# A change to a kernel

A Trainium2 kernel in raw Bass. Each change is traced through the code before it is run; then its result is given, and at the end why.

## The inputs

From the reference program:

~~~python
D_MODEL = 1024
BATCH = 1
SEQ = 256
DEPTH = 2
N_MIXERS = 2
N_CONV_LAYERS = (DEPTH + 1) // 2
N_POOL_LAYERS = DEPTH // 2
CONV_WIDTH = 3
POOL_WINDOWS = (2, 4, 8, 16)
N_POOL_GROUPS = len(POOL_WINDOWS)
POOL_GROUP_W = D_MODEL // N_POOL_GROUPS
N_KEYS = 128
N_EXPERTS = N_KEYS * N_KEYS
PEER_HEADS = 8
PEER_TOPK = 16
D_QUERY = 256
D_HALF = D_QUERY // 2
TOK_CHUNK = 128
N_MOD = 6
EPS = 1e-6
kernel_name = "hybrid_shortconv_pool_peer_adaln"
_drawn_inputs = setup_inputs
def setup_inputs(seed: int = 0) -> dict:
    key = jax.random.key(seed)
    ks = jax.random.split(key, 20)
    D = D_MODEL
    nrm = lambda k, shape, s: jax.random.normal(k, shape, jnp.float32) * s
    inv = D ** -0.5
    return {
        "x": nrm(ks[0], (BATCH, SEQ, D), 1.0),
        "c": nrm(ks[1], (BATCH, D), 1.0),
        "norm1_g": 1.0 + nrm(ks[2], (DEPTH, D), 0.05),
        "norm2_g": 1.0 + nrm(ks[3], (DEPTH, D), 0.05),
        "w_mod": nrm(ks[4], (DEPTH, D, N_MOD * D), 0.5 * inv),
        "b_mod": nrm(ks[5], (DEPTH, N_MOD * D), 0.02),
        "conv_w_in": nrm(ks[6], (N_CONV_LAYERS, D, 3 * D), inv),
        "conv_w": nrm(ks[7], (N_CONV_LAYERS, CONV_WIDTH, D), CONV_WIDTH ** -0.5),
        "conv_w_out": nrm(ks[8], (N_CONV_LAYERS, D, D), inv),
        "pool_w_in": nrm(ks[9], (N_POOL_LAYERS, D, D), inv),
        "pool_w_grp": nrm(ks[10], (N_POOL_LAYERS, N_POOL_GROUPS, POOL_GROUP_W, POOL_GROUP_W), POOL_GROUP_W ** -0.5),
        "pool_scale": 1.0 + nrm(ks[11], (N_POOL_LAYERS, D), 0.1),
        "pool_w_out": nrm(ks[12], (N_POOL_LAYERS, D, D), inv),
        "peer_w_q": nrm(ks[13], (DEPTH, D, PEER_HEADS * D_QUERY), inv),
        "peer_k1": nrm(ks[14], (DEPTH, N_KEYS, D_HALF), D_HALF ** -0.5),
        "peer_k2": nrm(ks[15], (DEPTH, N_KEYS, D_HALF), D_HALF ** -0.5),
        "peer_u": nrm(ks[16], (DEPTH, N_EXPERTS, D), inv),
        "peer_v": nrm(ks[17], (DEPTH, N_EXPERTS, D), 0.5),
        "final_g": 1.0 + nrm(ks[18], (D,), 0.05),
    }
def setup_inputs(seed=0):
    import zlib
    import numpy as np
    out = dict(_drawn_inputs(seed))
    spreads = {}
    factors = {}
    for name, (base, spread) in spreads.items():
        noise = np.random.default_rng([zlib.crc32(name.encode()), seed]).standard_normal(out[name].shape)
        drawn = base * np.exp(spread * noise) if base else spread * noise
        out[name] = __import__('jax').numpy.asarray(drawn.astype(out[name].dtype))
    for name, factor in factors.items():
        out[name] = (out[name] * factor).astype(out[name].dtype)
    return out
~~~

## The kernel

This version passes the check below. Parts that the changes do not touch are left out, as marked.

~~~python
from contextlib import ExitStack
import concourse.bass as bass
from concourse import mybir
F32 = mybir.dt.float32
F32R = mybir.dt.float32r
BF16 = mybir.dt.bfloat16
U32 = mybir.dt.uint32
ALU = mybir.AluOpType
ACT = mybir.ActivationFunctionType
AX_X = mybir.AxisListType.X
P = 128
D = 1024
DC = D // P
T = 256
TC = T // P
LAYERS = 2
NEXT = 5
MODS = 6
HEADS = 8
KEYS = 128
TOPK = 16
HALF = KEYS // 2
EPS = 1e-6
RING = 4
AHEAD = 3
WINDOWS = (16, 8, 4, 2)
PAD = max(WINDOWS)
TAPS = 3
SET = 8
SETS = P // SET
PAIRS = SET // 2
TURN = 76
FIRST_SET = 80
PARTS = 3
CHUNK = 1024
CHUNKS = KEYS * P // CHUNK
WRING = 4
WTILES = 2
GROUPS = KEYS // WTILES
LOWEST = -3.0e38
C_C, C_N1, C_N2 = 0, 8, 24
C_BM = 40
C_CW = C_BM + LAYERS * MODS * DC
C_PS = C_CW + TAPS * DC
C_FG = C_PS + DC
C_IOTA = C_FG + DC
C_EYE = C_IOTA + P
C_CNT = C_EYE + P
SMALL = C_CNT + len(WINDOWS) * PAD
HEAD = [(1, 0, 1), (1, 1, 1), (1, 2, 2), (1, 4, 2), (1, 6, 2), (0, 0, 2), (0, 2, 2), (0, 4, 2), (0, 6, 1), (0, 7, 1)]
STREAM = [[("conv_in", 24), ("conv_out", 8), ("query", 16), ("up", KEYS), ("down", KEYS)],
          [("pool_in", 8), ("pool_group", 4), ("pool_out", 8), ("query", 16), ("up", KEYS), ("down", KEYS)]]
def places():
    at, n = {}, 0
    for layer, runs in enumerate(STREAM):
        for name, tiles in runs:
            at[layer, name] = n
            n += tiles
    return at, n
class Steps:
    def __init__(self, eng, sem):
        self.eng, self.sem, self.n = eng, sem, 0
    def did(self, ins):
        ins.then_inc(self.sem, 1)
        self.n += 1
        return self.n
    def need(self, value):
        self.eng.wait_ge(self.sem, value)
    def link(self, ins):
        self.need(self.did(ins))
def program(nc, small, x_in, k_t, w_mod, conv_in, conv_out, query, up, down, pool_in, pool_group, pool_out,
            x_spill, out):
    AT, TILES = places()
# ... lines 74 to 78 left out
    with ExitStack() as ctx:
        def sb(name, shape, dt):
            return ctx.enter_context(nc.sbuf_tensor(name, shape, dt))
        def sem(name):
            return ctx.enter_context(nc.semaphore(name))
        A = sb("acts", [P, KEYS * T], F32)
# ... lines 85 to 87 left out
        mov_h = sb("mov_h", [P, DC, T], F32R)
        mov_l = sb("mov_l", [P, DC, T], F32R)
        sm = sb("sm", [P, SMALL], F32)
# ... lines 91 to 105 left out
        table = [nc.dram_tensor(f"table{n}", (P * KEYS * P, 1), F32, kind="Internal").ap() for n in range(LAYERS)]
# ... lines 107 to 112 left out
        def part(a, n):
            return A[:, a:a + n]
        X = part(0, DC * T).rearrange("p (c t) -> p c t", c=DC)
# ... lines 116 to 131 left out
        Z = part(B0 + 2560, DC * T).rearrange("p (c t) -> p c t", c=DC)
        UP = part(B0 + 4864, DC * (PAD + T)).rearrange("p (c t) -> p c t", c=DC)
        W1 = part(B0 + 7168, 2 * (PAD + T)).rearrange("p (c t) -> p c t", c=2)
        W2 = part(B0 + 7936, 2 * (PAD + T)).rearrange("p (c t) -> p c t", c=2)
        WS = part(B0 + 8704, 2 * PAD).rearrange("p (c t) -> p c t", c=2)
        ROWS = TC * HEADS
        E = part(B0, TC * D).rearrange("p (tc n) -> p tc n", tc=TC)
        B1 = TURN * T
        Q = part(B1, 2 * HEADS * T).rearrange("p (n t) -> p n t", n=2 * HEADS)
        S = part(B1 + 4096, ROWS * 2 * KEYS)
        EQ = part(B1 + 8192, 2 * 2 * TOPK * TOPK)
        o = B1 + 9216
        SC = part(o, T)
        FL = part(o + 256, T).bitcast(U32)
        IDX = part(o + 512, 2 * T).bitcast(U32)
        AB = part(o + 1024, 4 * TOPK).bitcast(U32)
        EX = part(o + 1088, 2 * T)
        GT1 = part(o + 1600, P)
        PLACE = part(o + 1600 + P, TOPK)
        SUM = part(o + 1856, ROWS)
        RS = part(o + 1872, ROWS)
        twice = part(15616, KEYS).bitcast(BF16).rearrange("p (n two) -> p n two", two=2)
        nothing = hot2[:].rearrange("p a b c d -> p (a b c d)").bitcast(F32)
# ... lines 155 to 159 left out
        def psum(name, n):
            return ctx.enter_context(nc.psum_tensor(name, [P, n, 512], F32))
        ps = psum("ps", 2)
# ... lines 163 to 167 left out
        product = sem("product")
        evac_dve = sem("evac_dve")
# ... lines 170 to 188 left out
        xr_done, mh_done, ml_done = sem("xr_done"), sem("mh_done"), sem("ml_done")
# ... lines 190 to 208 left out
        def tile_row(s):
            return raw[:, s]
        def flat(t):
            return t[:].rearrange("p a b -> p (a b)")
        def turned_back(c):
            b = (ps, acc)[c // 4]
            return b[:, c % 4 // 2, (c % 2) * T:(c % 2 + 1) * T]
        block = ctx.enter_context(nc.Block())
        @block.sync
        def _(sp):
            sp.sem_inc(mtile_used, 2)
            sp.sem_inc(next_used, NEXT)
            sp.dma_start(sm[:], small).then_inc(small_in, 16)
            def load(layer, name, j, s):
                n0 = AT[layer, name]
                static = isinstance(j, int)
                if not static or n0 + j >= RING:
                    sp.wait_ge(low_ready, j + (n0 - RING + 1))
                src = tiles_of[name, layer]
                src = src[j] if static else src[bass.ds(j, 1)].rearrange("a p n -> (a p) n")
                sp.dma_start(tile_row(s), src).then_inc(raw_full[s], 16)
            def load_mod(layer, m, k, t, slot):
                sp.wait_ge(mtile_used, t + 1)
                sp.dma_start(mtile[:, slot], w_mod[layer, k * P:(k + 1) * P, m * D:(m + 1) * D]
                             ).then_inc(mtile_in[slot], 16)
            for n, (m, k, ks) in enumerate(HEAD):
                if n == 2:
# ... lines 236 to 259 left out
            def run(layer, name, tiles, first=0):
                with sp.Fori(0, tiles // RING) as i:
                    for s in range(RING):
                        load(layer, name, i * RING + (first + s), s)
            def clear(layer, at):
                cols = bass.ds(at, CHUNK) if not isinstance(at, int) else slice(at, at + CHUNK)
                sp.dma_start(rows[layer][:, cols], nothing).then_inc(zeroed[layer], 16)
# ... lines 267 to 306 left out
                    def next_mod(i, q):
                        sp.wait_ge(next_used, i * NEXT + (q + 1))
                        w = w_mod[1, :, q * D:(q + 1) * D].rearrange("(k p) n -> k p n", p=P)
                        sp.dma_start(ntile[:, q], w[bass.ds(i, 1)].rearrange("a p n -> (a p) n")
                                     ).then_inc(next_in[q], 16)
# ... lines 312 to 328 left out
        def _(pool):
# ... lines 330 to 334 left out
            def add_gates(layer, p):
                pool.wait_ge(picked, layer * HEADS + p + 1)
                if layer or p:
                    pool.wait_ge(landed, 16 * TOPK * (layer * HEADS + p))
                for k in range(TOPK):
                    col = p * TOPK + k
                    nc.gpsimd.indirect_dma_start(
                        table[layer], bass.IndirectOffsetOnAxis(ap=DEST[:, col:col + 1], axis=0),
                        GT0[:, col:col + 1], None,
                        compute_op=ALU.add if p else ALU.bypass).then_inc(landed, 16)
            def fetch(layer, i, s, free):
                if free is not None:
                    pool.wait_ge(weighed, free)
                n = WTILES * P
                at = i * (WRING * n) + s * n
                cols = bass.ds(at, n) if not isinstance(at, int) else slice(at, at + n)
                nc.gpsimd.dma_start(wt[s], rows[layer][:, cols]).then_inc(wt_in[s], 16)
            for layer in range(LAYERS):
# ... lines 353 to 356 left out
                for s in range(WRING):
                    if s == 1:
                        pool.wait_ge(product, AT[layer, "down"] + RING)
                    fetch(layer, 0, s, layer * GROUPS - WRING + s + 1 if layer else None)
                with pool.Fori(0, GROUPS // WRING - 1) as i:
                    for s in range(WRING):
                        fetch(layer, i + 1, s, i * WRING + (layer * GROUPS + s + 1))
        @block.scalar
        def _(act):
            act.sem_inc(evac_act, 2)
            act.sem_inc(evac_dve, 2)
            def round_tile(n, s):
                act.wait_ge(product, n + 1)
                nc.scalar.activation(flat(high[s]), tile_row(s), ACT.Copy).then_inc(high_ready, 1)
            def arrived(k, s):
                act.wait_ge(raw_full[s], k * 16)
            def ahead(i, n0, s):
                t = s + AHEAD
                arrived(i + (n0 // RING + t // RING + 1), t % RING)
                round_tile(i * RING + (n0 + t), t % RING)
            def load_table(func):
                warm_count[0] += 1
                nc.scalar.activation(warm[:], eps[:], func).then_inc(warmed, 1)
                act.wait_ge(warmed, warm_count[0])
            warm_count = [0]
            def square(c):
                nc.scalar.activation(sq[:, c], X[:, c], ACT.Square).then_inc(sq_done, 1)
            def norm(k):
                if k == 0:
                    act.wait_ge(x_in_s, 16)
                    for c in range(DC):
                        square(c)
                elif k % 2:
                    act.dma_start(x_spill, flat2(X)).then_inc(spilled, 16)
                act.wait_ge(stat_done, k + 1)
                nc.scalar.activation(sd, gp[:, 0, 0:TC], ACT.Sqrt, bias=eps[:, 0:1],
                                     scale=1.0 / D).then_inc(sd_done, 1)
                if k == 4:
                    return
                if k == 0:
                    for n in range(AHEAD):
                        arrived(1, n)
                        nc.scalar.activation(flat(high[n]), tile_row(n), ACT.Copy).then_inc(high_ready, 1)
                shift = mod[:, (3 * (k % 2)) * DC:(3 * (k % 2) + 1) * DC]
                act.wait_ge(mod_taken, (2, 5, 7, 8)[k])
                for c in range(DC):
                    act.wait_ge(xr_done, DC * k + c + 1)
                    nc.scalar.activation(mov_h[:, c], xr[:, c], ACT.Identity,
                                         bias=shift[:, c:c + 1]).then_inc(mh_done, 1)
            def flat2(v):
                return v.rearrange("p c t -> p (c t)")
            def split_z(free, ready):
                for c in range(DC):
                    act.wait_ge(*free(c))
                    act.wait_ge(*ready(c))
                    nc.scalar.activation(mov_h[:, c], Z[:, c], ACT.Copy).then_inc(mh_done, 1)
            def only_round(n0, tiles):
                with act.Fori(0, tiles // RING) as i:
                    for s in range(RING):
                        ahead(i, n0, s)
            def round_and_square(n0, evac0):
                for c in range(DC + 1):
                    if c < DC:
                        ahead(c // RING, n0, c % RING)
                    if c:
                        act.wait_ge(evac_dve, 2 + evac0 + c)
                        nc.scalar.activation(sq[:, c - 1], X[:, c - 1], ACT.Square).then_inc(sq_done, 1)
            act.dma_start(keys, k_t[0]).then_inc(keys_in, 16)
            act.wait_ge(small_in, 16)
            nc.scalar.activation(ctmp[:], sm[:, C_C:C_C + DC], ACT.Exp, scale=-1.0).then_inc(cexp, 1)
            act.wait_ge(const_ready, 2)
            load_table(ACT.Sqrt)
            for layer in range(LAYERS):
                norm_k = 2 * layer
                norm(norm_k)
                if layer == 0:
                    only_round(AT[0, "conv_in"], 24)
                    split_z(lambda c: (freed, c + 1), lambda c: (evac_dve, 2 + 3 * (c + 1)))
                    round_and_square(AT[0, "conv_out"], 24)
                else:
                    only_round(AT[1, "pool_in"], 8)
                    split_z(lambda c: (product, AT[1, "pool_group"] + RING), lambda c: (z_ready, c + 1))
                    only_round(AT[1, "pool_group"], 4)
                    split_z(lambda c: (product, AT[1, "pool_out"] + RING), lambda c: (evac_dve, 2 + 32 + 8 + c // 2 + 1))
                    round_and_square(AT[1, "pool_out"], 44)
                norm(norm_k + 1)
                n0 = AT[layer, "query"]
                load_table(ACT.Gelu)
                with act.Fori(0, 16 // RING) as i:
                    for s in range(RING):
                        ahead(i, n0, s)
                        act.wait_ge(product, i * RING + (n0 + s + 1 + RING))
                        nc.scalar.activation(A[:, bass.ds(i * (RING * T) + (B1 + s * T), T)],
                                             ps[:, s % 2, 0:T], ACT.Copy).then_inc(evac_act, 1)
                act.wait_ge(spilled, 16 * (layer + 1))
                n0 = AT[layer, "up"]
                def gelu(i, first, s):
                    ahead(i, n0 + first, s)
                    act.wait_ge(product, i * RING + (n0 + first + s + 1 + RING))
                    nc.scalar.activation(A[:, bass.ds(i * (RING * T) + (first + s) * T, T)],
                                         ps[:, s % 2, 0:T], ACT.Gelu).then_inc(evac_act, 1)
                def gelus(first, trips):
                    with act.Fori(0, trips) as i:
                        for s in range(RING):
                            gelu(i, first, s)
                for n in range(8):
                    gelu(0, n - n % RING, n % RING)
                    act.wait_ge(score_done, 8 * layer + n + 1)
                    if n == 0:
                        act.wait_ge(gate2_used, DC * (layer + 1))
                    nc.scalar.activation(S[:, n * 512:(n + 1) * 512], gp[:, n % 2, :], ACT.Copy
                                         ).then_inc(score_out, 1)
                exps = {(HEADS + 1) * p + 11: p for p in range(HEADS)}
                for j in range(8, TURN + 2 * HEADS):
                    if j in exps:
                        p = exps[j]
                        act.wait_ge(soft_in, HEADS * layer + p + 1)
                        sc = SC[:, TC * p * TOPK:TC * (p + 1) * TOPK]
                        nc.scalar.activation(sc, sc, ACT.Exp).then_inc(soft_exp, 1)
                        load_table(ACT.Gelu)
                    gelu(0, j - j % RING, j % RING)
                act.wait_ge(turned, layer + 1)
                gelus(TURN + 2 * HEADS, (KEYS - TURN - 2 * HEADS) // RING)
                n0 = AT[layer, "down"]
                def weight(g, s, group):
                    act.wait_ge(weighed, group + (layer * GROUPS + 1))
                    nc.scalar.activation(mov_h[:, s], A[:, bass.ds(g * T, T)] if not isinstance(g, int)
                                         else A[:, g * T:(g + 1) * T], ACT.Copy).then_inc(wh_ready, 1)
                for half in range(2):
                    first = half * HALF
                    act.wait_ge(weighted, (2 * layer + half + 1) * SETS)
                    for s in range(AHEAD):
                        act.wait_ge(product, n0 + first + s + 1 + (RING - 1 - s if half == 0 else 0))
                        weight(first + s, s, (first + s) // WTILES)
                    with act.Fori(0, HALF // RING - 1) as i:
                        for s in range(RING):
                            ahead(i, n0 + first, s)
                            weight(i * RING + (first + s + AHEAD), (s + AHEAD) % RING, i * (RING // WTILES) + (first + s + AHEAD) // WTILES)
                    last = n0 + first + HALF - RING
                    if half == 1:
                        load_table(ACT.Sqrt)
                    ahead(0, last, 0)
                    weight(first + HALF - 1, RING - 1, (first + HALF - 1) // WTILES)
                    if half == 0:
                        for s in range(1, RING):
                            ahead(0, last, s)
                def evac(b):
                    act.wait_ge(acc_done, 3 * layer + b + 1)
                    nc.scalar.activation(E[:, b % 2, (b // 2) * 512:(b // 2 + 1) * 512], acc[:, b, :], ACT.Copy
                                         ).then_inc(acc_out_act, 1)
                def squares(c0):
                    for c in range(c0, c0 + DC // 2):
                        act.wait_ge(x_ready, layer * DC + c + 1)
                        square(c)
                evac(0)
                squares(0)
                if layer == 0:
                    ahead(0, last, 1)
                    ahead(0, last, 2)
                evac(2)
                if layer == 0:
                    ahead(0, last, 3)
                squares(DC // 2)
            norm(4)
        @block.vector
        def _(dve):
            steps = Steps(dve, step)
            did, need, link = steps.did, steps.need, steps.link
            def turn(v, n):
                return v.rearrange("p (r n) -> p r n", n=n)
            def rest_of(n):
                if n < TILES:
                    dve.wait_ge(high_ready, n + 1)
                    nc.vector.tensor_tensor(flat(low[n % RING]), tile_row(n % RING),
                                            flat(high[n % RING]).bitcast(F32), ALU.subtract).then_inc(low_ready, 1)
            def slot(n):
                rest_of(n + AHEAD)
            dve.wait_ge(cexp, 1)
# ... lines 535 to 541 left out
            def add_mod(m, tile, k, first):
                c = cact[:, k:k + 1]
                if first:
                    return nc.vector.tensor_scalar(macc[:, m], tile, c, None, ALU.mult)
                return nc.vector.scalar_tensor_tensor(macc[:, m], tile, c, macc[:, m], ALU.mult, ALU.add)
            def head_mod(m):
                for n, (block_, k0, ks) in enumerate(HEAD):
                    if block_ == m:
                        dve.wait_ge(mhead_in[n], 16)
                        for k in range(k0, k0 + ks):
                            link(add_mod(m, mhead[:, m, k], k, k == 0))
                dve.sem_inc(macc_done, 1)
            sums = [0]
            def finish_mod(layer, ms):
                sums[0] += 1
                dve.wait_ge(msum_done, sums[0])
                for m in ms:
                    a, b = m * DC, (m + 1) * DC
                    bm = C_BM + layer * MODS * DC
                    ins = nc.vector.tensor_tensor(mod[:, a:b], gp[:, 1, a:b], sm[:, bm + a:bm + b], ALU.add)
                ins.then_inc(mod_taken, 1)
                dve.wait_ge(mod_taken, sums[0])
            def norm(k, shift_last=None):
                g0 = (C_N1, C_N2)[k % 2] + (k // 2) * DC
                if k == 0:
                    head_mod(1)
                dve.wait_ge(sd_done, k + 1)
                link(nc.vector.reciprocal(rstd, sd))
                for tc in range(TC):
                    nc.vector.tensor_scalar(diag[:, tc], eye, rstd[:, tc:tc + 1], None, ALU.mult
                                            ).then_inc(diag_done, 1)
                if k == 0:
                    head_mod(0)
                    finish_mod(0, (1,))
                if k < 4:
                    scale = mod[:, (3 * (k % 2) + 1) * DC:(3 * (k % 2) + 2) * DC]
                    link(nc.vector.scalar_tensor_tensor(gs[:], scale, 1.0, sm[:, g0:g0 + DC], ALU.add, ALU.mult))
                    weight = gs[:]
                else:
                    weight = sm[:, C_FG:C_FG + DC]
                if k == 0:
                    rest_of(0)
                if k == 2:
                    rest_of(AT[1, "pool_in"] + 1)
                dve.wait_ge(spread_done, k + 1)
                if k < 4:
                    shift = mod[:, (3 * (k % 2)) * DC:(3 * (k % 2) + 1) * DC]
                def scaled(c):
                    dst = xr[:, c] if k < 4 else A[:, B0 + c * T:B0 + (c + 1) * T]
                    nc.vector.scalar_tensor_tensor(dst, X[:, c], weight[:, c:c + 1], gp[:, 0, T:2 * T], ALU.mult,
                                                   ALU.mult).then_inc(xr_done, 1)
                def rest(c):
                    moved[0] += 1
                    dve.wait_ge(mh_done, moved[0])
                    nc.vector.scalar_tensor_tensor(mov_l[:, c], xr[:, c], shift[:, c:c + 1],
                                                   mov_h[:, c].bitcast(F32), ALU.add,
                                                   ALU.subtract).then_inc(ml_done, 1)
                for c in range(DC):
                    if k == 0 and c == DC // 2:
                        shift_last()
                    scaled(c)
                if k == 0:
                    rest_of(1)
                if k == 2:
                    rest_of(AT[1, "pool_in"] + 2)
                if k < 4:
                    for c in range(DC):
                        rest(c)
                if k == 0:
                    rest_of(2)
            moved = [0]
            def split_z(c0=0, c1=DC):
                for c in range(c0, c1):
                    moved[0] += 1
                    dve.wait_ge(mh_done, moved[0])
                    nc.vector.tensor_tensor(mov_l[:, c], Z[:, c], mov_h[:, c].bitcast(F32),
                                            ALU.subtract).then_inc(ml_done, 1)
            def bank(n0, j):
                slot(n0 + j)
                dve.wait_ge(product, n0 + j + 1 + RING)
                return ps[:, j % 2, 0:T]
            def use_mtile(m, k, t, slot_):
                dve.wait_ge(mtile_in[slot_], t)
                add_mod(m, mtile[:, slot_], k, False).then_inc(mtile_used, 1)
            def residual(n0, layer):
                t0 = layer * (DC - 2)
                def add_squares(c):
                    if c >= 2:
                        dve.wait_ge(total_done, t0 + c - 1)
                    dve.wait_ge(sq_done, (2 * layer + 1) * DC + c + 1)
                    nc.vector.tensor_tensor(total, sq[:, 0] if c == 1 else total, sq[:, c],
                                            ALU.add).then_inc(total_done, 1)
                for c in range(DC):
                    slot(n0 + c)
                    if layer == 0:
                        dve.wait_ge(shift2_in[c % 2], (c // 2 + 1) * 16)
                        if c:
                            dve.wait_ge(shift2_used, c)
                        add_mod(3, mhead[:, 1, c], c, c == 0).then_inc(shift2_used, 1)
                    if c >= 2:
                        add_squares(c - 1)
                    if layer == 0 and c in (0, 4):
                        finish_mod(0, (2,) if c == 0 else (4,))
                    dve.wait_ge(product, n0 + c + 1 + RING)
                    nc.vector.scalar_tensor_tensor(X[:, c], ps[:, c % 2, 0:T], mod[:, 2 * DC + c:2 * DC + c + 1],
                                                   X[:, c], ALU.mult, ALU.add).then_inc(evac_dve, 1)
            def retrieval(layer, n0):
                tile = [0]
                def beside():
                    slot(n0 + tile[0])
                    tile[0] += 1
                def four(p):
                    return [(r, side, S[:, (2 * p + r) * 2 * KEYS + side * KEYS:][:, 0:KEYS])
                            for r in range(2) for side in range(2)]
                def index(p, r, side):
                    a = ((2 * p + r) * 2 + side) * TOPK
                    return IDX[:, a:a + TOPK]
                def best(p, r):
                    a = (2 * p + r) * TOPK
                    return SC[:, a:a + TOPK], FL[:, a:a + TOPK]
                def numbers(p):
# ... lines 663 to 706 left out
                    nc.vector.scalar_tensor_tensor(DEST[:, one], PLACE, float(P),
                                                   tok[:].broadcast_to([P, TOPK]),
                                                   ALU.mult, ALU.add).then_inc(picked, 1)
                before = iter(())
                for p in range(DC):
# ... lines 712 to 769 left out
                    nc.vector.tensor_tensor(sc, sc, RS[:, 2 * p:2 * p + 2].unsqueeze(2).broadcast_to([P, 2, TOPK]),
                                            ALU.subtract).then_inc(soft_in, 1)
                    for _ in before:
                        pass
# ... lines 774 to 789 left out
                link(nc.vector.tensor_copy(gate[:, :, 0], full))
                nc.vector.tensor_tensor(rest, full, gate[:, :, 0], ALU.subtract).then_inc(turned_out, 1)
                dve.wait_ge(turned_out, 3 * (layer + 1))
                link(nc.vector.tensor_copy(gate[:, :, 1], rest))
                link(nc.vector.tensor_tensor(rest, rest, gate[:, :, 1], ALU.subtract))
                link(nc.vector.tensor_copy(gate[:, :, 2], rest))
            def hots(half, k):
                u = k % 2
                def over(v, n):
                    v = v[:, k * SET:(k + 1) * SET].rearrange("p (h two) -> p h two", two=2)
                    return v.unsqueeze(2).broadcast_to([P, PAIRS, n, 2])
                def number(a, b):
                    return iota[:, a:b].unsqueeze(1).broadcast_to([P, PAIRS, b - a, 2])
# ... lines 803 to 808 left out
                nc.vector.tensor_tensor(
                    hot1[:, u].rearrange("p h n e two -> p (h n) e two"),
                    eq.unsqueeze(2).broadcast_to([P, PAIRS, PARTS, HALF, 2]).rearrange("p h n e two -> p h n (e two)"),
                    parts.unsqueeze(2).broadcast_to([P, PAIRS * PARTS, HALF, 2]), ALU.mult).then_inc(hot1_ready, 1)
            def weigh(layer, half, k):
                u = k % 2
                dve.wait_ge(scattered, (2 * layer + half) * SETS + k + 1)
                a = A[:, half * B0:half * B0 + HALF * T].rearrange("p (g t) -> p g t", t=T)
                a = a[:, :, P + k * SET:P + (k + 1) * SET]
                g = gp[:, u, :].rearrange("p (t g) -> p g t", t=SET)
                nc.vector.tensor_tensor(a, a, g, ALU.mult).then_inc(weighted, 1)
            def weigh_first(layer, q):
                dve.wait_ge(wt_in[q % WRING], 16 * (layer * (GROUPS // WRING) + q // WRING + 1))
                a = A[:, WTILES * q * T:WTILES * (q + 1) * T].rearrange("p (g t) -> p g t", t=T)[:, :, 0:P]
                nc.vector.tensor_tensor(a, a, wt[q % WRING].rearrange("p (g t) -> p g t", t=P),
                                        ALU.mult).then_inc(weighed, 1)
            def two_sets(half, k):
                for n in range(2):
                    weigh(layer, half, k + n)
                for n in range(2, 4):
                    if k + n < SETS:
                        hots(half, k + n)
            for layer in range(LAYERS):
                if layer == 0:
                    norm(0, lambda: finish_mod(0, (0,)))
                    n0 = AT[0, "conv_in"]
                    link(nc.vector.memset(vp, 0.0))
                    dve.wait_ge(const_ready, 4)
                    for j in range(DC):
                        q = j % 2
                        w = [sm[:, C_CW + k * DC + j:C_CW + k * DC + j + 1] for k in range(TAPS)]
                        p = bank(n0, 3 * j)
                        nc.vector.tensor_copy(cs[:, q], p).then_inc(evac_dve, 1)
                        use_mtile(2, j, (j + 1) * 16, 0)
                        p = bank(n0, 3 * j + 1)
                        dve.wait_ge(evac_dve, 2 + 3 * j + 1)
                        nc.vector.tensor_tensor(vp[:, q, 2:2 + T], p, cs[:, q], ALU.mult).then_inc(evac_dve, 1)
                        dve.wait_ge(evac_dve, 2 + 3 * j + 2)
                        link(nc.vector.tensor_scalar(cv[:, 0], vp[:, q, 0:T], w[0], None, ALU.mult))
                        link(nc.vector.scalar_tensor_tensor(cv[:, 1], vp[:, q, 1:1 + T], w[1], cv[:, 0],
                                                            ALU.mult, ALU.add))
                        three = did(nc.vector.scalar_tensor_tensor(cv[:, 2], vp[:, q, 2:2 + T], w[2], cv[:, 1],
                                                                   ALU.mult, ALU.add))
                        slot(n0 + 3 * j + 2)
                        if j == DC - 1:
                            split_z(0, DC - 1)
                        dve.wait_ge(product, n0 + 3 * j + 3 + RING)
                        need(three)
                        nc.vector.tensor_tensor(Z[:, j], ps[:, (3 * j + 2) % 2, 0:T], cv[:, 2],
                                                ALU.mult).then_inc(evac_dve, 1)
                        if j == DC - 1:
                            split_z(DC - 1)
                        use_mtile(4, j, (j + 1) * 16, 1)
                        dve.wait_ge(mtile_used, 2 + 2 * j + 2)
                    residual(AT[0, "conv_out"], 0)
                    finish_mod(0, (3,))
                    norm(1)
                else:
                    norm(2)
                    n0 = AT[1, "pool_in"]
                    link(nc.vector.memset(UP[:, :, 0:PAD], 0.0))
                    for g, w in enumerate(WINDOWS):
                        for j in (2 * g, 2 * g + 1):
                            p = bank(n0, j)
                            nc.vector.tensor_copy(UP[:, j, PAD:PAD + T], p).then_inc(evac_dve, 1)
                        dve.wait_ge(evac_dve, 2 + 32 + 2 * g + 2)
                        src, span, spare = UP[:, 2 * g:2 * g + 2], 1, [W1, W2]
                        end = PAD + T
                        while span < w:
                            dst = spare[0]
                            lo = 2 * span - 1
                            link(nc.vector.tensor_tensor(dst[:, :, lo:end], src[:, :, lo:end],
                                                         src[:, :, lo - span:end - span], ALU.add))
                            src, span, spare = dst, 2 * span, spare[::-1]
                        u = UP[:, 2 * g:2 * g + 2]
                        z = Z[:, 2 * g:2 * g + 2]
                        counts = sm[:, C_CNT + g * PAD:C_CNT + (g + 1) * PAD].unsqueeze(1).broadcast_to([P, 2, PAD])
                        link(nc.vector.tensor_tensor(WS, src[:, :, PAD:2 * PAD], counts, ALU.mult))
                        link(nc.vector.scalar_tensor_tensor(z, src[:, :, PAD:end], 1.0 / w, u[:, :, PAD:end],
                                                            ALU.mult, ALU.subtract))
                        nc.vector.tensor_tensor(z[:, :, 0:PAD], WS, u[:, :, PAD:2 * PAD],
                                                ALU.subtract).then_inc(z_ready, 2)
                    split_z()
                    finish_mod(1, (2, 3))
                    n0 = AT[1, "pool_group"]
                    for j in range(4):
                        p = bank(n0, j)
                        for c in range(2):
                            ins = nc.vector.tensor_scalar(Z[:, 2 * j + c], ps[:, j % 2, c * T:(c + 1) * T],
                                                          sm[:, C_PS + 2 * j + c:C_PS + 2 * j + c + 1], None, ALU.mult)
                        ins.then_inc(evac_dve, 1)
                    split_z()
                    finish_mod(1, (4,))
                    residual(AT[1, "pool_out"], 1)
                    norm(3)
                for j in range(16):
                    slot(AT[layer, "query"] + j)
                    if j % 2:
                        k = j // 2
                        dve.wait_ge(gate2_in[k], (layer + 1) * 16)
                        if k:
                            dve.wait_ge(gate2_used, DC * layer + k)
                        add_mod(5, mhead[:, 1, k], k, k == 0).then_inc(gate2_used, 1)
                n0 = AT[layer, "up"]
                retrieval(layer, n0)
                hots(0, 0)
                hots(0, 1)
                dve.wait_ge(evac_act, 2 + layer * (16 + KEYS) + 16 + HALF)
                k = 0
                for j in range(FIRST_SET, KEYS):
                    slot(n0 + j)
                    if (j - FIRST_SET) % 6 == 4:
                        two_sets(0, k)
                        k += 2
                weigh_first(layer, 0)
                n0 = AT[layer, "down"]
                def low_weight(g):
                    if g < KEYS:
                        s = g % RING
                        dve.wait_ge(wh_ready, g + (layer * KEYS + 1))
                        nc.vector.tensor_tensor(mov_l[:, s], A[:, g * T:(g + 1) * T], mov_h[:, s].bitcast(F32),
                                                ALU.subtract).then_inc(wl_ready, 1)
                for g in range(AHEAD):
                    if g == WTILES:
                        weigh_first(layer, 1)
                    low_weight(g)
                hots(1, 0)
                hots(1, 1)
                dve.wait_ge(evac_act, 2 + (layer + 1) * (16 + KEYS))
                for j in range(HALF):
                    slot(n0 + j)
                    if j + AHEAD < HALF:
                        low_weight(j + AHEAD)
                    if j + 2 < GROUPS:
                        weigh_first(layer, j + 2)
                    if j % 8 == 2:
                        two_sets(1, j // 8 * 2)
                for g in range(AHEAD):
                    low_weight(HALF + g)
                for j in range(HALF - AHEAD):
                    slot(n0 + HALF + j)
                    low_weight(HALF + j + AHEAD)
                    i, q = j // 8, j % 8
# ... lines 952 to 956 left out
                def evac(b):
                    nc.vector.tensor_copy(E[:, b % 2, (b // 2) * 512:(b // 2 + 1) * 512], acc[:, b, :]
                                          ).then_inc(acc_out_dve, 1)
                def add_to_x(c0):
                    for c in range(c0, c0 + DC // 2):
                        if c % 2 == 0:
                            dve.wait_ge(back, (layer * DC + c) // 2 + 1)
                        nc.vector.scalar_tensor_tensor(X[:, c], turned_back(c),
                                                       mod[:, 5 * DC + c:5 * DC + c + 1], X[:, c],
                                                       ALU.mult, ALU.add).then_inc(x_ready, 1)
                dve.wait_ge(acc_done, 3 * layer + 2)
                evac(1)
                dve.wait_ge(reloaded, 16 * (layer + 1))
                add_to_x(0)
                for c in range(1, DC // 2):
# ... lines 972 to 974 left out
                    nc.vector.tensor_tensor(total, sq[:, 0] if c == 1 else total, sq[:, c],
                                            ALU.add).then_inc(half_done, 1)
                dve.wait_ge(product, n0 + KEYS + RING)
                evac(3)
                add_to_x(DC // 2)
                slot(n0 + KEYS - 3)
                if layer == 0:
                    finish_mod(1, (0, 1))
# ... lines 983 to 985 left out
        def _(pe):
# ... lines 987 to 989 left out
            def mod_products(m):
                for c in range(DC):
                    ins = nc.tensor.matmul(gp[:, 1, m * DC + c:m * DC + c + 1], macc[:, m, c * P:(c + 1) * P],
                                           ones[:, 0:1], start=True, stop=True)
                return ins
            def sum_mod(ms):
                if sums[0]:
                    pe.wait_ge(mod_taken, sums[0])
                sums[0] += 1
                for m in ms:
                    ins = mod_products(m)
                ins.then_inc(msum_done, 1)
            def keep_warm(n):
                for _ in range(n):
                    nc.tensor.matmul(acc[:, 3, 0:P], zeros[:], zeros[:], start=True, stop=True)
            def token_sums(src, first, last):
                for tc in range(TC):
                    ins = nc.tensor.matmul(gp[:, 0, tc:tc + 1], src[:, tc * P:(tc + 1) * P], ones[:, 0:1],
                                           start=(first and tc == 0), stop=last, skip_group_check=True)
                if last:
                    ins.then_inc(stat_done, 1)
            def square_sums(k, c0, c1):
                for c in range(c0, c1):
                    pe.wait_ge(sq_done, DC * k + c + 1)
                    token_sums(sq[:, c], c == 0, c == DC - 1)
            def total_sums(k):
                pe.wait_ge(total_done, (k // 2 + 1) * (DC - 2))
                token_sums(total, True, False)
                square_sums(k, DC - 1, DC)
            def spread(k):
                for tc in range(TC):
                    pe.wait_ge(diag_done, TC * k + tc + 1)
                    ins = nc.tensor.matmul(gp[:, 0, T + tc * P:T + (tc + 1) * P], ones[:], diag[:, tc],
                                           start=True, stop=True)
                ins.then_inc(spread_done, 1)
            moved = [0]
            def moving(c):
                pe.wait_ge(ml_done, moved[0] * DC + c + 1)
            def first_two(layer, name, evac, evac0):
                late = name == "conv_in"
                pe.wait_ge(low_ready, AT[layer, name] + (1 if late else 2))
                pe.wait_ge(evac, evac0 + 2)
                def one(s, w, m, c, first, last):
                    return nc.tensor.matmul(ps[:, s, 0:T], w[s][:, c], m[:, c], start=first, stop=last)
                for c in range(DC):
                    pe.wait_ge(mh_done, moved[0] * DC + c + 1)
                    for s in range(2):
                        one(s, high, mov_h, c, c == 0, False)
                        if s == 0 or not late:
                            one(s, low, mov_h, c, False, False)
                if late:
                    pe.wait_ge(low_ready, AT[layer, name] + 2)
                    for c in range(DC):
                        one(1, low, mov_h, c, False, False)
                lag = DC // 2
                for c in range(DC + lag):
                    if c < DC:
                        moving(c)
                        ins = one(0, high, mov_l, c, False, c == DC - 1)
                        if c == DC - 1:
                            ins.then_inc(product, 1)
                    if c >= lag:
                        ins = one(1, high, mov_l, c - lag, False, c - lag == DC - 1)
                ins.then_inc(product, 1)
            def three(dst, s, c, mv, first, last, skip=False):
                for n, (w, m) in enumerate(((high, mov_h), (high, mov_l), (low, mov_h))):
                    ins = nc.tensor.matmul(dst, w[s][:, c], m[:, mv], start=(first and n == 0),
                                           stop=(last and n == 2), skip_group_check=skip)
                return ins
            def project(layer, name, i, s, evac, evac0, last=False):
                pe.wait_ge(low_ready, i * RING + (AT[layer, name] + s + 1))
                pe.wait_ge(evac, i * RING + (evac0 + s + 1))
                for c in range(DC):
# ... lines 1063 to 1070 left out
                else:
                    ins.then_inc(product, 1)
            def run(layer, name, tiles, evac, evac0, behind_norm=False):
                if behind_norm:
# ... lines 1075 to 1086 left out
            for layer in range(LAYERS):
# ... lines 1088 to 1113 left out
                else:
# ... lines 1115 to 1117 left out
                    for s in range(RING):
                        pe.wait_ge(low_ready, AT[1, "pool_group"] + s + 1)
                        pe.wait_ge(evac_dve, 40 + s + 1)
                        for oc in range(2):
                            for kc in range(2):
                                pe.wait_ge(ml_done, moved[0] * DC + 2 * s + kc + 1)
                                ins = three(ps[:, s % 2, oc * T:(oc + 1) * T], s, 2 * oc + kc, 2 * s + kc,
                                            kc == 0, kc == 1)
                        ins.then_inc(product, 1)
                    moved[0] += 1
                    sum_mod((4,))
# ... lines 1129 to 1135 left out
                def up_tile(i, first, s, per=RING):
                    pe.wait_ge(low_ready, i * per + (n0 + first + s + 1))
                    pe.wait_ge(evac_act, i * per + (out_act + 16 + first + s + 1))
                    for c in range(DC):
                        ins = three(ps[:, s % 2, 0:T], s % RING, c, c, c == 0, c == DC - 1)
                    ins.then_inc(product, 1)
                def scores(n):
                    if n == 0:
# ... lines 1144 to 1154 left out
                def scatter(half, i, k, per=0):
                    k0 = (2 * layer + half) * SETS
                    u = k % 2
                    pe.wait_ge(hot1_ready, i * per + (k0 + k + 1))
                    for j in range(SET):
                        for n in range(PARTS):
                            ins = nc.tensor.matmul(gp[:, u, j * HALF:(j + 1) * HALF], hot2[:, u, j // 2, :, j % 2],
                                                   hot1[:, u, j // 2, n, :, j % 2], start=(n == 0),
                                                   stop=(n == PARTS - 1))
                    ins.then_inc(scattered, 1)
# ... lines 1165 to 1195 left out
                for half in range(2):
                    def down_banks(s, banks, closing):
                        for b in banks:
                            tok = slice(b % 2 * P, (b % 2 + 1) * P)
                            cols = slice(b // 2 * 512, (b // 2 + 1) * 512)
                            for n, (v, w) in enumerate(((high, mov_h), (low, mov_h), (high, mov_l))):
                                ins = nc.tensor.matmul(acc[:, b, :], w[:, s, tok], flat(v[s])[:, cols], start=False,
                                                       stop=(closing and n == 2), skip_group_check=True)
                            if closing and b < 3:
                                ins.then_inc(acc_done, 1)
                        return ins
                    def arrived(i, s, per=RING):
                        pe.wait_ge(low_ready, i * per + (n0 + half * HALF + s + 1))
                        pe.wait_ge(wl_ready, i * per + (layer * KEYS + half * HALF + s + 1))
                    def down_tile(i, s, per=RING):
                        arrived(i, s, per)
                        down_banks(s % RING, range(4), False).then_inc(product, 1)
                    if half == 0:
                        with pe.Fori(0, HALF // 8) as i:
# ... lines 1215 to 1220 left out
                        def next_sum(m):
                            if layer == 0:
                                pe.wait_ge(next_used, NEXT + NEXT * (DC - 1) + m + 1)
                                if m == 0:
                                    pe.wait_ge(weighted, 2 * SETS)
                                    pe.wait_ge(mod_taken, sums[0])
                                    sums[0] += 1
                                ins = mod_products(m)
                                if m == 1:
                                    ins.then_inc(msum_done, 1)
# ... lines 1231 to 1240 left out
                def turn_back(c0):
                    pe.wait_ge(acc_out_act, 2 * layer + c0 // 4 + 1)
                    pe.wait_ge(acc_out_dve, 2 * layer + c0 // 4 + 1)
                    for c in range(c0, c0 + DC // 2):
                        for tc in range(TC):
                            ins = nc.tensor.transpose(turned_back(c)[:, tc * P:(tc + 1) * P],
                                                      E[:, tc, c * P:(c + 1) * P], eye)
                        if c % 2:
                            ins.then_inc(back, 1)
                for s in range(RING):
                    down_banks(s, (2, 3), s == RING - 1).then_inc(product, 1)
                    if s == 0:
                        turn_back(0)
# ... lines 1254 to 1259 left out
def kernel(**inputs):
# ... lines 1261 to 1264 left out
    def chunks(v):
        v = v.reshape(-1, DC, P)
        return v.transpose(2, 0, 1).reshape(P, -1)
    def tiles(w):
        k, n = w.shape
        return w.reshape(k // P, P, n // P, P).transpose(2, 1, 0, 3).reshape(n // P, P, k)
# ... lines 1271 to 1273 left out
    pool_out = a["pool_w_out"][0].reshape(groups, -1, D)[::-1].reshape(D, D)
# ... lines 1275 to 1294 left out
        "pool_out": tiles(pool_out),
# ... lines 1296 to 1298 left out
    for name, v in arrays.items():
        arrays[name] = v = np.ascontiguousarray(v)
        args.append(nc.dram_tensor(name, v.shape, mybir.dt.from_np(v.dtype), kind="ExternalInput").ap())
    x_spill = nc.dram_tensor("x_spill", (P, DC * T), F32, kind="Internal").ap()
    out = nc.dram_tensor("out", (P, DC * T), F32, kind="ExternalOutput").ap()
# ... lines 1304 to 1308 left out
~~~

## The check

Each version is built for the chip and then run in the instruction-level simulator with its race detector on. The run must end, and the outputs must be finite and agree with the reference within bounds. A version can fail by a data race, a semaphore race, a deadlock, NaN or inf, wrong values, a read of memory that it has not written, or a refusal by the build. The simulator fills memory that was never written with NaN and refuses most reads of bytes that still belong to an earlier tile.

## Change 1, to the kernel above

~~~diff
--- before.py
+++ after.py
@@ -436,8 +436,13 @@
                 else:
                     only_round(AT[1, "pool_in"], 8)
                     split_z(lambda c: (product, AT[1, "pool_group"] + RING), lambda c: (z_ready, c + 1))
-                    only_round(AT[1, "pool_group"], 4)
-                    split_z(lambda c: (product, AT[1, "pool_out"] + RING), lambda c: (evac_dve, 2 + 32 + 8 + c // 2 + 1))
+                    n0 = AT[1, "pool_group"]
+                    for j in range(4):
+                        ahead(0, n0, j)
+                        act.wait_ge(product, n0 + j + 1 + RING)
+                        for c in range(2 * j, 2 * j + 2):
+                            nc.scalar.activation(mov_h[:, c], ps[:, j % 2, (c % 2) * T:(c % 2 + 1) * T], ACT.Copy,
+                                                 scale=sm[:, C_PS + c:C_PS + c + 1]).then_inc(mh_done, 1)
                     round_and_square(AT[1, "pool_out"], 44)
                 norm(norm_k + 1)
                 n0 = AT[layer, "query"]
@@ -892,12 +897,15 @@
                     finish_mod(1, (2, 3))
                     n0 = AT[1, "pool_group"]
                     for j in range(4):
-                        p = bank(n0, j)
-                        for c in range(2):
-                            ins = nc.vector.tensor_scalar(Z[:, 2 * j + c], ps[:, j % 2, c * T:(c + 1) * T],
-                                                          sm[:, C_PS + 2 * j + c:C_PS + 2 * j + c + 1], None, ALU.mult)
-                        ins.then_inc(evac_dve, 1)
-                    split_z()
+                        slot(n0 + j)
+                        for c in range(2 * j, 2 * j + 2):
+                            moved[0] += 1
+                            dve.wait_ge(mh_done, moved[0])
+                            nc.vector.scalar_tensor_tensor(
+                                mov_l[:, c], ps[:, j % 2, (c % 2) * T:(c % 2 + 1) * T], sm[:, C_PS + c:C_PS + c + 1],
+                                mov_h[:, c].bitcast(F32), ALU.mult, ALU.subtract).then_inc(ml_done, 1)
+                        dve.wait_ge(ml_done, moved[0])
+                        dve.sem_inc(evac_dve, 1)
                     finish_mod(1, (4,))
                     residual(AT[1, "pool_out"], 1)
                     norm(3)
~~~

### Trace

1. Hunks in order.
   - Hunk 1 (ScalarE): `only_round(AT[1, "pool_group"], 4)` and the second `split_z` go. In their place, each tile j runs `ahead(0, n0, j)`, waits on `product`, and does two Copy activations from `ps[:, j % 2, ...]` to `mov_h[:, c]`, scaled by `sm[:, C_PS + c]`, each incrementing `mh_done`.
   - Hunk 2 (VectorE): the scaled copy into `Z` and the `split_z()` go. In their place, `slot`, a wait on `mh_done`, a `scalar_tensor_tensor` from the same `ps` half into `mov_l[:, c]` incrementing `ml_done`, then a wait and `dve.sem_inc(evac_dve, 1)`.

2. Weight ring, with n0 = AT[1,"pool_group"]. At j=0, `ahead` has t=3 and rounds tile n0+3 after `product` >= n0+4, meaning tile n0-1 is done, since tile n reports as n+1+RING. At j=1 it rounds n0+4 after n0+5, which is tile n0 done. At j=3 it rounds n0+6 after n0+7, tile n0+2 done. The old loop made the same four calls. `slot(n0+j)` calls `rest_of(n0+j+3)`, which waits for `high_ready` n0+j+4, supplied by `ahead(0, n0, j)`. The ring count is intact.

3. Could the engines wait in a circle? PE tile 0 needs `low_ready` n0+1, produced by earlier slots, and `evac_dve` 41. After pool_in the count is 2+32+8 = 42, so tiles 0 and 1 start. ScalarE then sees `product` n0+5, VectorE sees two `mh_done` increments, and `evac_dve` becomes 43. Tile 2 waits for 40+2+1 = 43 and tile 3 for 44. The last trip leaves 46. `round_and_square(..., 44)` waits for 2+44+c from c=1, that is 47, the first residual increment. No cycle appears, and the totals match.

4. Is `mov_h` overwritten while PE still needs the former contents? PE tile s reads moving chunks `2 * s + kc`, so tile 0 reads 0 and 1, tile 2 reads 4 and 5, and tile 3 reads 6 and 7. ScalarE writes chunks 2j and 2j+1 only after `product` n0+j+1+RING, raised by tile j's last matmul. Matmuls complete in program order. VectorE's earlier read of those chunks in the first `split_z` is covered too: tile j waited on `ml_done` for both. The line `act.wait_ge(product, n0 + j + 1 + RING)` closes it.

5. Same question for `mov_l`: VectorE writes chunk c after `dve.wait_ge(mh_done, moved[0])`, and that activation followed tile j's completion. Can the early `ml_done` increments satisfy a group-tile wait wrongly? All eight increments of the first `split_z` precede them on VectorE, so the values PE seeks already stand. `moved[0]` advances by eight in total, as before, so later counts agree.

6. Does `dve.sem_inc(evac_dve, 1)` fire early? A sequencer increment is no completion signal by itself. Here `dve.wait_ge(ml_done, moved[0])` stands before it; `ml_done` has one increment per value of `moved[0]`. Both VectorE reads have ended, and `mh_done` has shown both ScalarE reads ended. Tile j+2 therefore cannot overwrite bank j%2 under a reader.

7. Operands: `sm` is an SBUF fp32 [P,1] scale, loaded before ScalarE's `small_in` wait. VectorE takes only one tensor from PSUM, and `mov_h` comes from SBUF. The outputs go to SBUF. Copy with a pointer scale: the ScalarE page allows scale as a pointer, though the builder's own treatment of Copy is not shown. Numerically mov_h + mov_l recovers the scaled product, and bias is absent in both. `Z` loses its second contents; the printed consumers after this phase use mov_h/mov_l, not `Z`. `run` is partly left out, so its waits cannot be traced.

8. Now both readers inside one tile. `ps` is `[P, 2, 512]` fp32, so `ps[:, j % 2]` is exactly 512*4 = 2048 bytes, one bank. The halves 0:256 and 256:512 share that bank on all four quadrants. At j=0, ScalarE issues c=0 (`mh_done` +1) and at once c=1, with no wait between. VectorE at c=0 needs only the first new `mh_done` increment. It then reads `ps[:, 0, 0:T]`.

9. What orders that VectorE read against ScalarE's c=1 read of `ps[:, 0, T:2T]`? ScalarE waits for nothing from VectorE before c=1; VectorE waits for c=1 only before its own second read. So nothing orders them. ScalarE's c=1 lasts at least about 0.833*256 = 213 ns, and begins about when c=0 retires, exactly when VectorE is released. Unless VectorE is still in `slot`, the streams overlap. At j=2 the same happens in bank 0, at j=1 and j=3 in bank 1.

10. Is a read beside a read harmless? The Trainium skill's PSUM page says otherwise: any two different engines on one bank and quadrant collide, ScalarE read with VectorE read included, disjoint columns too; wrong data can follow. Before the change ScalarE took its input from `Z` in SBUF, and VectorE alone read these banks. The final VectorE read of c=2j+1 is ordered after both activations, so only the first of each pair is exposed. PE meanwhile writes the other bank, since tile j+2 waits on `evac_dve`.

11. Weighing: ring counts, chunk reuse and bank release all hold. The one open pair is ScalarE's second-half read against VectorE's first-half read of the same `ps` bank, repeated for four tiles. It would be met first as a PSUM bank conflict. The reservation is whether the detector counts two reads as a conflict; if it does not, the values should agree and the version would pass. The forecast is a bank conflict.

Verdict before the run: it fails with a data race (chance of passing: 36 in 100).

### Result

The version failed with a data race.

~~~text
PsumBankConflict: PSUM bank conflict (core 0): DVE READ(ps) and the earlier Activation READ(ps) both use PSUM bank 0, partitions 0-31, and nothing orders them: the earlier instruction is Activation instruction #689 and engine DVE is only synchronized with Activation instructions through #688.
Prior Instruction I-2984 : ACT Activation out=[dt.float32r@mov_h_set+256:[[2048, 128], [1, 256]]] in=[dt.float32@ps_set+256:[[1024, 128], [1, 256]], 0, dt.float32@sm_set+161:[[496, 128], [1, 1]], 0] func=ActivationFunctionType.Copy  update:S[mh_done]++1
Current Instruction I-6331 : DVE TensorScalarPtr wait:S[mh_done]>=41 out=[dt.float32r@mov_l_set:[[2048, 128], [1, 256]]] in=[dt.float32@ps_set:[[1024, 128], [1, 256]], dt.float32@sm_set+160:[[496, 128], [1, 1]], dt.float32@mov_h_set:[[2048, 128], [1, 256]]] op0=AluOpType.mult reverse0=False op1=AluOpType.subtract reverse1=False apply_transpose=False is_tensor_scalar_addr=False is_scalar_tensor_tensor=True is_tensor_tensor_scan=False negate_second_output=False  update:S[ml_done]++1
~~~

## Trying a fix

Step 9 of the trace found this. Activation #689 is the read of `ps_set+256`, the second half of bank 0; the wait `mh_done` >= 41 shows VectorE only #688. VectorE must wait for both activations of a tile, 42 here, before its first read.

~~~diff
--- before.py
+++ after.py
@@ -899,7 +899,7 @@
                     for j in range(4):
                         slot(n0 + j)
+                        moved[0] += 2
+                        dve.wait_ge(mh_done, moved[0])
                         for c in range(2 * j, 2 * j + 2):
-                            moved[0] += 1
-                            dve.wait_ge(mh_done, moved[0])
                             nc.vector.scalar_tensor_tensor(
                                 mov_l[:, c], ps[:, j % 2, (c % 2) * T:(c % 2 + 1) * T], sm[:, C_PS + c:C_PS + c + 1],
~~~

Both ScalarE reads of a tile now precede both VectorE reads, in all four tiles. ScalarE waits for nothing from VectorE between its two activations, so no circle forms. `moved[0]` still gains eight, and the wait on `ml_done` still covers both subtractions before `evac_dve` rises. The next tile uses the other bank. What remains is a fault the first message hid, such as the pointer scale of Copy or a left-out wait in `run`; neither looks likely. Chance of passing: 88 in 100.

The patched version passed the check.

The run confirms that ordering both ScalarE reads of a tile before VectorE's first read clears the check; the patched version was not run on a chip. It cures the fault: the wait now covers the read that was open. It gives up only the overlap of VectorE's first-half read with ScalarE's second-half read, and the rest of the change stays.

## Why change 1 failed

The deciding rule is that two different engines may not access one PSUM bank and quadrant unordered, a read beside a read included, even at disjoint columns. It is in the message and in the Trainium skill's PSUM page. That page measured `PSUM_COLLISION` and wrong data on trn2 for this pairing, so on a chip the data would be at risk wherever the reads overlap in time (not run). Before the change, `Z` in SBUF kept ScalarE off these banks in this phase.

The trace in hindsight. The forecast was right. Steps 8 and 9 decided it, and they hold.

Step 10 rightly limits the exposure to VectorE's first read of each pair.

The result settles the doubt in step 11: the detector does count two reads as a conflict. Step 7's doubt about the builder and Copy with a pointer scale is settled for this build, since the recorded activation carries `sm` as an operand, and the patched version's values passed. Step 7 also noted that `run` is partly left out; the finding did not rest on it.

To carry over. When two different engines access one PSUM bank and quadrant, reads included, check that each access of the one is ordered with each access of the other, even at disjoint columns. A wait per piece does not order different pieces of the same bank.
